# A change to a kernel

A Trainium2 kernel in Tile. Each change is traced through the code before it is run; then its result is given, and at the end why.

## The inputs

From the reference program:

~~~python
D_MODEL = 1024
BATCH = 1
SEQ = 256
DEPTH = 2
CTX_LEN = 256
GRID_W = 64
N_HEADS = 8
N_KV_HEADS = 2
KV_GROUP = N_HEADS // N_KV_HEADS
HEAD_DIM = 128
ATTN_WIDTH = N_HEADS * HEAD_DIM
KV_WIDTH = N_KV_HEADS * HEAD_DIM
ROPE_AXIS_DIM = HEAD_DIM // 2
ROPE_THETA = 10000.0
Q_BLOCK = 128
HYENA_WIDTH = D_MODEL // 2
HYENA_PROJ = 3 * HYENA_WIDTH
SHORT_CONV = 3
FILTER_EMB = 33
FILTER_BANDS = (FILTER_EMB - 1) // 2
FILTER_HIDDEN = 64
FILTER_OUT_GAIN = 0.05
DECAY_TARGET = 1e-2
FAST_DECAY_PCT = 0.3
SLOW_DECAY_PCT = 1.5
N_BRANCHES = 2
GATE_WIDTH = N_BRANCHES * D_MODEL
PROJ_WIDTH = ATTN_WIDTH + 2 * KV_WIDTH + HYENA_PROJ + GATE_WIDTH
PROJ_SPLITS = (ATTN_WIDTH, ATTN_WIDTH + KV_WIDTH, ATTN_WIDTH + 2 * KV_WIDTH,
               ATTN_WIDTH + 2 * KV_WIDTH + HYENA_PROJ)
D_FF = (8 * D_MODEL + 3 * 256 - 1) // (3 * 256) * 256
N_MOD = 6
EPS = 1e-6
DEPTH_2 = 1
MEM_LEN = 256
HEAD_DIM_2 = 64
CONV_CH = D_MODEL // 4
ATTN_HEADS = (3 * D_MODEL // 4) // HEAD_DIM_2
def setup_inputs(seed=0):
    out = dict(first_inputs(seed))
    for name, value in second_inputs(seed + 1).items():
        if name != "x":
            out[name + "_2"] = value
    return out
def setup_inputs(seed=0):
    import zlib
    import numpy as np
    out = dict(_drawn_inputs(seed))
    spreads = {}
    factors = {'q_norm': 8.0,
     'k_norm': 8.0,
     'conv_b': 3.909,
     'mix_norm_g_2': 2.735,
     'conv_dw_b_2': 3.619,
     'conv_ln_g_2': 4.065,
     'conv_ln_b_2': 5.256,
     'conv_out_g_2': 4.342,
     'attn_out_g_2': 4.543,
     'xattn_norm_g_2': 8.0,
     'mem_norm_g_2': 8.0,
     'moe_norm_g_2': 2.698,
     'b_group_2': 4.195,
     'b_router_2': 8.0,
     'final_norm_g_2': 2.848}
    for name, (base, spread) in spreads.items():
        noise = np.random.default_rng([zlib.crc32(name.encode()), seed]).standard_normal(out[name].shape)
        drawn = base * np.exp(spread * noise) if base else spread * noise
        out[name] = jnp.asarray(drawn.astype(out[name].dtype))
    for name, factor in factors.items():
        out[name] = (out[name] * factor).astype(out[name].dtype)
    return out
~~~

## The kernel

This version passes the check below. Parts that the changes do not touch are left out, as marked.

~~~python
import collections
import itertools
import types
import numpy as np
import concourse.bass as bass
import concourse.tile as tile
from concourse import mybir
from concourse.bass import ds
F32 = mybir.dt.float32
F32R = mybir.dt.float32r
BF16 = mybir.dt.bfloat16
I32 = mybir.dt.int32
AF = mybir.ActivationFunctionType
OP = mybir.AluOpType
AX = mybir.AxisListType.X
D = 1024
KC = D // 128
DFF = 2816
FC = DFF // 128
SEQ = 256
TAPS = 31
HEADS2 = 12
MEM_HEADS = 4
# ... lines 24 to 31 stand in the diff
    return a.reshape(-1, 128).T
def _units(w):
    k, n = w.shape
    return np.ascontiguousarray(w.reshape(k // 128, 128, n // 128, 128).transpose(2, 1, 0, 3))
def column_parameters(p):
    parts, at, n = [], {}, 0
    def add(name, block):
        nonlocal n
        at[name] = n
        n += block.shape[1]
        parts.append(block)
# ... lines 43 to 58 left out
    for g in ("mix_norm_g", "xattn_norm_g", "mem_norm_g", "moe_norm_g", "conv_dw_b", "conv_ln_g", "conv_ln_b",
# ... lines 60 to 64 left out
def shape_tables():
# ... lines 66 to 69 left out
    col = (pos % 64).astype(np.float32)
    ang = np.concatenate([row[:, None] * inv, col[:, None] * inv], axis=1).astype(np.float64)
# ... lines 72 to 90 left out
    t["ident"] = np.eye(128, dtype=np.float32)
# ... lines 92 to 104 left out
    t["slots"] = np.tile(np.arange(1, CAP + 1, dtype=np.float32), (128, 1))
# ... lines 106 to 147 left out
        return self
    def __call__(self, *args, **kw):
        return self
    def __enter__(self):
        return self
    def __exit__(self, *args):
        return False
FAR = 1e9
BLOCK = object()
class Part:
    def __init__(self, ap, n=1):
        self.ap, self.left, self.eta, self.scales = ap, n, None, []
    def __getitem__(self, key):
        return self.ap[key]
    @property
    def ready(self):
        return self.left <= 0
    def done(self):
        self.left -= 1
class Timer:
    LAG = 0.12
    EACH = 0.0
    LEAST = 0.107
    LATE = 2.5
    FIX = {"PE": 0.0, "DVE": 0.06, "ACT": 0.1, "POOL": 0.9, "DMA": 0.0}
    PER = {"DVE": 1.04e-3, "ACT": 0.83e-3, "POOL": 2e-3}
# ... lines 174 to 176 left out
    def issue(self, engine, op, aps, kw):
        outs = [aps[0]] + ([kw["accum_out"]] if kw.get("accum_out") is not None else [])
        ins = aps[1:] + [v for k, v in kw.items() if k != "accum_out" and isinstance(v, bass.AP)]
        size = max(int(np.prod(a.shape[1:])) for a in aps)
        if op == "dma_start":
            engine = "DMA"
            start, cost = max(self.free["DMA"], self.free["PE"]), int(np.prod(aps[0].shape)) * 4 / 360e3
        else:
            start = self.free[engine]
            if engine == "PE":
                n = int(np.prod(aps[0].shape[1:]))
                slow = aps[-1].dtype == F32
                cost = n / 2400 * (2 if op == "transpose" or n == 128 else 4 if slow else 1)
                if "tile_position" in kw:
                    cost /= 4
                cost = max(cost, self.LEAST if slow else 0.03) + self.EACH
            else:
                cost = self.FIX[engine] + size * self.PER[engine]
        for a in ins:
            t, e = self.wrote.get(a.name, (0.0, engine))
            start = max(start, t + (self.LAG if e != engine else 0.0))
        for a in outs:
            t, e = self.wrote.get(a.name, (0.0, engine))
            if e != engine:
# ... lines 201 to 204 left out
        end = start + cost
        self.free[engine] = end
        late = self.LATE if engine == "DMA" else 0.0
        for a in ins:
            if self.read.get(a.name, (0.0, engine))[0] <= end:
                self.read[a.name] = (end, engine)
        for a in outs:
            self.wrote[a.name] = (end + late, engine)
    def there(self, x):
        if isinstance(x, float):
            return x
        if isinstance(x, Part):
            if x.ready:
                return max(map(self.there, [x.ap, *x.scales]))
            return FAR if x.eta is None else x.eta
        if not isinstance(x, bass.AP):
            return x() if isinstance(x, types.FunctionType) else 0.0
        return self.wrote.get(x.name, (0.0, ""))[0] + self.LAG
class Engine:
    def __init__(self, timer, engine, name):
        self.timer, self.engine, self.name = timer, engine, name
    def __getattr__(self, op):
        fn, timer, name = getattr(self.engine, op), self.timer, self.name
        def call(*args, **kw):
            aps = [a for a in args if isinstance(a, bass.AP)]
# ... lines 230 to 242 left out
class Stream:
# ... lines 244 to 268 left out
    def run(self):
# ... lines 270 to 275 left out
        while self.split < min(self.loaded, self.pos + self.splits):
            d = self.split - self.pos
            if t.there(self.raw[self.split]) > max(now, t.free["ACT"]) + self.net.SOON or \
# ... lines 279 to 281 left out
    def get(self, *key, unit=True):
        self.seen.append((key, unit))
# ... lines 284 to 303 left out
class Squares:
    def __init__(self, net, T):
        self.net, self.T, self.acc, self.ps = net, T, None, None
        self.adds, self.sums = 6 * T // 512 - 1, 2 * T // 512 + 1
    def add(self, xs, last=False):
        net = self.net
        for x in xs:
            first = not last and self.acc is None
            t = net.wp.tile([128, 512], F32, name="acc", tag="acc", bufs=1) if first else net.tmp()
# ... lines 313 to 328 left out
    def all(self):
        net = self.net
        while self.sums and not net.dry:
# ... lines 332 to 334 left out
        net.flush()
        return self.ps
class Net:
    TOL = 0.15
    EASE = 1.5
    BEHIND = 0.3
    PACE = 1.5
    NEAR = 0.1
    SOON = 0.1
# ... lines 344 to 350 stand in the diff
    def __init__(self, tc, a, at, orders, dbg, stop):
        self.tc, self.a, self.at, self.dbg, self.stop = tc, a, at, dbg, stop
        self.dry = orders is None
        self.timer = Timer()
        self.nc = tc if self.dry else Engines(tc.nc, self.timer)
        self.pending = collections.deque()
        self.fillers, self.bg, self.sums = [], [], []
        self.ahead, self.piece, self.todo = 0, collections.deque(), self.pieces()
        o = orders or [None] * 4
# ... lines 360 to 364 left out
    def u(self, shape, dt=F32):
        return self.wp.tile(shape, dt, name="u", tag="u", bufs=NSLOT)
    def tmp(self, shape=(128, 512), dt=F32):
        return self.wp.tile(list(shape), dt, name="t", tag="t", bufs=NTMP)
    def small(self, n, dt=F32):
        return self.wp.tile([128, n], dt, name="s", tag="s", bufs=24)
    def ps(self, shape=(128, 512), dt=F32):
        return self.pp.tile(list(shape), dt, name="ps", tag="ps", bufs=8)
    def col(self, name, j=0, n=1):
        i = self.at[name] + j
        return self.cols[:, i:i + n]
    def ahead_of(self, n):
        self.W.loads, self.W.splits = n + self.MORE, n
    def defer(self, fn, *deps, engine="DVE"):
        self.pending.append((deps, engine, fn))
    def tick(self):
        t = self.timer
        again = True
        while again:
            again = False
            for _ in range(len(self.pending)):
                deps, engine, fn = self.pending.popleft()
                if all(t.there(d) <= max(t.free["PE"], t.free[engine]) + self.NEAR for d in deps):
                    fn()
                    again = True
                else:
                    self.pending.append((deps, engine, fn))
        for s in self.streams:
            s.run()
        while self.sums and not self.dry and self.stall(self.sums[0][1]) <= self.TOL:
# ... lines 395 to 398 left out
    def when(self, entry):
        return max((self.timer.there(d) for d in entry[0]), default=0.0)
    def first_pending(self):
        return min(map(self.when, self.pending))
# ... lines 403 to 409 left out
    def need(self, part):
        while not (part.ready or self.dry):
            self.force()
    def stall(self, deps):
        return max((self.timer.there(d) for d in deps), default=0.0) - self.timer.free["PE"]
# ... lines 415 to 423 left out
        live = [[g, ()] for g in gens]
# ... lines 425 to 478 left out
    def divide(self, items, parts=(), then=None):
        for hi, _, src, *f in items:
            self.nc.scalar.activation(hi, src, AF.Copy, scale=f[0] if f else 1.0)
# ... lines 482 to 492 left out
        if not self.dry:
            eta = max(t.there(items[-1][0]), t.free["DVE"]) + 1.1e-3 * sum(int(np.prod(i[0].shape[1:])) for i in items)
            for p in parts:
                p.eta = eta
# ... lines 497 to 502 left out
    def gemm(self, keys, xs, T=512, n=None, cuts=None, together=False, stream=None):
        stream = stream or self.W
        m = 512 // T
        cuts = cuts or (0, n or len(xs))
        xs = xs if len(cuts) > 2 else [xs]
        outs = [[] for _ in cuts[1:]]
        def place():
            for out in outs:
                out.append(self.ps().rearrange("p (c t) -> p c t", t=T))
        def one(i, j, k, w, first):
            x = xs[j][k - cuts[j]]
# ... lines 514 to 517 left out
        if together:
            ws = []
            for key in keys:
                ws.append((yield from stream.get(*key)))
            self.ahead_of(self.AFTER)
            for j in range(len(cuts) - 1):
                for k in range(cuts[j], cuts[j + 1]):
                    while len(xs[j]) <= k - cuts[j]:
                        yield BLOCK
                    yield (*[p for w in ws for p in w], xs[j][k - cuts[j]])
# ... lines 528 to 532 left out
        else:
            for i, key in enumerate(keys):
                w = yield from stream.get(*key)
                for j in range(len(cuts) - 1):
                    for k0 in range(cuts[j], cuts[j + 1], 4):
                        ks = range(k0, min(k0 + 4, cuts[j + 1]))
                        while len(xs[j]) <= ks[-1] - cuts[j]:
                            yield BLOCK
                        yield (*w, *[xs[j][k - cuts[j]] for k in ks])
# ... lines 542 to 561 left out
    def chunks(self, n, T, pieces=1):
        parts, tiles = [], []
        for _ in range(n // 2):
            if T > SEQ:
                t = [self.u([128, 2, T], F32R) for _ in range(2)]
                parts += [Part(x, pieces) for x in t]
                tiles.append([(x[:, 0:1], x[:, 1:2]) for x in t])
            else:
                t = self.u([128, 2, 2, T], F32R)
                parts += [Part(t[:, 0], pieces), Part(t[:, 1], pieces)]
                tiles.append([(t[:, :, 0], t[:, :, 1])])
# ... lines 573 to 575 left out
    def transpose(self, out, in_):
        self.nc.tensor.transpose(out, in_, self.ident)
    def token_sums(self, ps, accs, first=True, last=True):
# ... lines 579 to 585 left out
        self.nc.vector.tensor_scalar(v, ps, mul, add, op0=OP.mult, op1=OP.add)
# ... lines 587 to 594 left out
        ps = self.ps()[:, :accs[0].shape[1] // 128]
        self.token_sums(ps, accs)
        return (yield from self.spread_rms(ps, width, eps))
    def spread_rms(self, ps, width, eps=1e-6):
# ... lines 599 to 604 left out
    def modulated(self, xs, rb, gain, shift, out, streams=(0, 1), early=False):
# ... lines 606 to 612 left out
        if early:
            done = [product(x) for x in xs]
            yield
        parts, tiles = self.chunks(KC, T)
        out += parts
        for p, x in enumerate(xs):
            ts = done[p] if early else product(x)
            for c in range(2):
                t = ts[c * len(ts) // 2][:, c % (512 // T), :]
                for i, s in enumerate(streams):
                    o = t[:, i * SEQ:(i + 1) * SEQ]
                    j = 2 * p + c
                    if s or len(streams) == 1 and c:
                        nc.scalar.activation(o, o, AF.Identity, bias=shift(j, s), scale=gain(j, s))
# ... lines 627 to 630 left out
    def norm_gain(self, xs, rb, name, out):
        nc = self.nc
        parts, tiles = self.chunks(2 * len(xs), SEQ)
        out += parts
        for p, x in enumerate(xs):
            t = self.tmps(SEQ)[0]
            for c in range(2):
                nc.vector.scalar_tensor_tensor(t[:, c], x[:, c], self.col(name, 2 * p + c), rb, op0=OP.mult,
# ... lines 639 to 641 left out
    def modulation(self, l, grp):
        nc = self.nc
        ps = None
# ... lines 645 to 660 left out
        nc.scalar.activation(t, ps, AF.Copy)
        yield (t,)
        pt = self.ps()
        for b in range(4):
            self.transpose(pt[:, b * 128:(b + 1) * 128], t[:, b * 128:(b + 1) * 128])
        src = pt.rearrange("p (b i s) -> p i b s", b=4, i=4)[:, :, :, :2]
        m = self.mod[l][:, grp * 16:(grp + 1) * 16, :].rearrange("p (i b) s -> p i b s", b=4)
        bias = self.col(f"b_mod{l}", grp * 16, 16).rearrange("p (i b) -> p i b", b=4)
# ... lines 669 to 671 left out
    def modulation_sums(self, l, grp):
        nc = self.nc
        vectors = (0, 1) if (l, grp) in ((0, 1), (0, 2), (1, 0)) else (0,)
        for half in range(2):
# ... lines 676 to 694 left out
            nc.scalar.activation(t[:n], ps[:n], AF.Copy)
            yield (t,)
            pt = self.ps()
            for b in range(4):
                nc.tensor.transpose(pt[:, b * n:(b + 1) * n], t[:n, b * 128:(b + 1) * 128], self.ident[:n, :n])
            src = pt[:, :4 * n].rearrange("p (b v i s) -> p v i b s", b=4, v=len(vectors), i=2)
            m = self.mod[l][:, grp * 16 + half * 8:grp * 16 + half * 8 + 8, :].rearrange("p (i b) s -> p i b s", b=4)
            bias = self.col(f"b_mod{l}", grp * 16 + half * 8, 8).rearrange("p (i b) -> p i b", b=4)
# ... lines 703 to 705 left out
    def gain_columns(self, l, which, m):
        g = self.cp.tile([128, KC, 2], F32, name=f"g{which}{l}")
        for s in range(1 if (l, which) == (1, "ffn") else 2):
            self.nc.vector.scalar_tensor_tensor(g[:, :, s], self.mod[l][:, m * 8:m * 8 + 8, s], 1.0,
                                                self.col(f"norm_{which}{l}", 0, 8), op0=OP.add, op1=OP.mult)
        return g
    def sin_of(self, ps, i):
        nc = self.nc
        a, n, r = (self.tmp([128, 256]) for _ in range(3))
        nc.vector.tensor_scalar(a, ps, self.col(f"fb{i}"), self.col(f"ff{i}"), op0=OP.add, op1=OP.mult)
# ... lines 716 to 747 left out
    def spectra(self, z, w1, w23):
# ... lines 749 to 759 left out
        for l in range(2):
# ... lines 761 to 776 left out
            for ri, src in ((0, hp), (1, hm)):
                self.K[l].append(self.u([128, 2, 512]))
# ... lines 779 to 781 left out
                for fb in range(2):
# ... lines 783 to 789 left out
                    nc.scalar.activation(self.K[l][ri][:, fb], ps, AF.Copy, scale=1.0 / 256)
# ... lines 791 to 805 left out
    def kv_proj(self, l, streams, kT, V):
# ... lines 807 to 812 left out
        kp, kt = self.chunks(2, 512)
        sq, kg = [], []
        def unit(c):
            w = yield from self.W.get("w_in", l, 8 + c)
            o = None
            for i, xs in enumerate(streams):
                for k0 in range(0, KC, 4):
                    while len(xs) < KC:
                        yield BLOCK
                    yield (*w, *xs[k0:k0 + 4])
                    if o is None:
                        o = self.ps()
                    for k in range(k0, k0 + 4):
                        for p in (*w, xs[k]):
                            self.need(p)
                        self.mm3(o[:, i * T:(i + 1) * T], w[0][:, k, :], w[1][:, k, :], xs[k][:, 0, :T],
                                 xs[k][:, 1, :T], k == 0, k == KC - 1)
            self.background()
            return o
        def turned(c, t):
            pt = self.ps()
            for i in range(4):
                self.transpose(pt[:, i * 128:(i + 1) * 128], t[:, i * 128:(i + 1) * 128])
            cs = slice(c * 128, (c + 1) * 128)
            self.divide([(vs[i][:, 0, cs], vs[i][:, 1, cs], pt[:, i * 128:(i + 1) * 128]) for i in range(4)], vs)
        def scaled(j):
# ... lines 839 to 841 left out
            def one():
# ... lines 843 to 846 left out
                self.divide([(*kt[0][j], kg[j])], [kp[j]])
            self.defer(one, r, engine="PE")
        for j in range(2):
            o = yield from unit(j)
            sq.append(self.tmp())
            kg.append(self.tmp().rearrange("p (c t) -> p c t", c=1))
            nc.scalar.activation(sq[j], o, AF.Square)
            nc.scalar.activation(kg[j][:, 0], o, AF.Copy, scale=self.col(f"k_norm{l}"))
            self.defer(lambda j=j: scaled(j), sq[j], engine="PE")
        for c in range(2):
            o = yield from unit(2 + c)
            t = self.tmp()
            nc.scalar.activation(t, o, AF.Copy)
# ... lines 860 to 862 left out
    def q_proj(self, l, h, g, T, Q, R):
        nc = self.nc
        parts, tiles = self.chunks(4, T)
        Q += parts
        n = T // 128
        for p in range(2):
# ... lines 869 to 873 left out
            for a, b in zip(t, pq):
                nc.scalar.activation(a, b, AF.Copy, scale=self.col(f"q_norm{l}"))
# ... lines 876 to 887 left out
    def softmax(self, ps, n, scale):
        nc = self.nc
        m, nb, sm, rs = ([self.small(1) for _ in ps] for _ in range(4))
        P = [Part(self.tmp()) for _ in ps]
        for i, p in enumerate(ps):
            nc.vector.tensor_reduce(m[i], p[:, :n], axis=AX, op=OP.max)
        for i, p in enumerate(ps):
            nc.vector.scalar_tensor_tensor(nb[i], m[i], -1.0, scale[i], op0=OP.mult, op1=OP.mult)
        for i, p in enumerate(ps):
            nc.scalar.activation(P[i][:, :n], p[:, :n], AF.Exp, bias=nb[i], scale=scale[i], accum_out=sm[i])
        def rest(i):
            nc.vector.reciprocal(rs[i], sm[i])
            P[i].scales.append(self.diagonal(rs[i]))
            P[i].done()
        for i in range(len(ps)):
            if not self.dry:
                P[i].eta = self.timer.there(sm[i]) + 0.8
            self.defer(lambda i=i: rest(i), sm[i])
        return P
    def diagonal(self, col):
        if self.dry:
            return None
        d = self.wp.tile([128, 128], F32, name="dg", tag="dg", bufs=NDIAG)
        self.times(d, self.ident, col)
        return d
    def times(self, out, x, col):
        t = self.timer.free
        if t["ACT"] < t["DVE"]:
            self.nc.scalar.activation(out, x, AF.Copy, scale=col)
        else:
            self.nc.vector.tensor_scalar(out, x, col, None, op0=OP.mult)
    def attention(self, kT, V, Q, R, units):
        nc = self.nc
        def scores(u, hs):
            g, i, k0, nk = u
            q = slice(i * 128, (i + 1) * 128)
            n = nk * 128
            ks = slice(k0 * 128, k0 * 128 + n)
            ps = [self.ps() for _ in hs]
            for hh, p in zip(hs, ps):
                hd = 4 * g + hh
                self.need(Q[hd])
                self.need(kT[g])
                self.mm3(p[:, :n], Q[hd][:, 0, q], Q[hd][:, 1, q], kT[g][:, 0, ks], kT[g][:, 1, ks], True, True)
            return self.softmax(ps, n, [R[4 * g + hh][:, i:i + 1] for hh in hs])
        def turn(P, kt):
            ps = self.ps()
            for hh in range(4):
                self.need(P[hh])
                self.nc.tensor.matmul(ps[:, hh * 128:(hh + 1) * 128], P[hh][:, kt * 128:(kt + 1) * 128],
                                      P[hh].scales[0], start=True, stop=True)
            o = Part(self.u([128, 2, 512], F32R))
            self.divide([(o[:, 0], o[:, 1], ps)], [o])
            return o
        def values(u, ps, part, kt):
            g, i, k0, nk = u
            gs = slice(g * 128, (g + 1) * 128)
            v = V[k0 + kt]
            self.need(v)
            self.need(part)
            self.mm3(ps, v[:, 0, gs], v[:, 1, gs], part[:, 0], part[:, 1], kt == 0, kt == nk - 1)
        def finish(u, ps):
            g, i = u[:2]
            q = slice(i * 128, (i + 1) * 128)
            o = [Q[4 * g + hh] for hh in range(4)]
            self.divide([(o[hh][:, 0, q], o[hh][:, 1, q], ps[:, hh * 128:(hh + 1) * 128]) for hh in range(4)])
        def score_steps(u, hs):
            g = u[0]
            while len(kT) <= g or any(4 * g + hh not in R or not self.known(Q[4 * g + hh]) for hh in hs) or \
                    not self.known(kT[g]):
                yield BLOCK
            yield (kT[g], *[x for hh in hs for x in (Q[4 * g + hh], R[4 * g + hh])])
            return scores(u, hs)
        last = None
        for u in units + [None]:
            P = []
            if u:
                P += yield from score_steps(u, (0, 1))
            if last:
                v, PP = last
                yield PP
                PT = [turn(PP, kt) for kt in range(2)]
            if u:
                P += yield from score_steps(u, (2, 3))
            if last:
                yield PT
                ps = self.ps()
                for kt in range(2):
                    values(v, ps, PT[kt], kt)
                if v[3] > 2:
                    PT = [turn(PP, kt) for kt in range(2, 4)]
                    yield PT
                    for kt in range(2, 4):
                        values(v, ps, PT[kt - 2], kt)
                finish(v, ps)
            last = [u, P]
    def known(self, part):
        return part.ready or part.eta is not None or self.dry
    def short_conv(self, l, ps, c0, out, then=None):
# ... lines 987 to 990 left out
        for p, o, c in each:
            nc.scalar.activation(o, p, AF.Identity, bias=self.col(f"conv_b{l}", c), scale=self.col(f"conv_w1{l}", c))
        def rest():
            for p, o, c in each:
                o = o.rearrange("p (s t) -> p s t", t=SEQ)
                i = p.rearrange("p (s t) -> p s t", t=SEQ)
                nc.vector.scalar_tensor_tensor(o[:, :, 1:], i[:, :, :-1], self.col(f"conv_w0{l}", c), o[:, :, 1:],
                                               op0=OP.mult, op1=OP.add)
                nc.vector.scalar_tensor_tensor(o[:, :, :-1], i[:, :, 1:], self.col(f"conv_w2{l}", c), o[:, :, :-1],
# ... lines 1000 to 1003 left out
    def hy_vx(self, l, h, T, VX):
        pairs = self.pairs(T)
        for p in range(2):
# ... lines 1007 to 1009 left out
            def then(vx=vx, t=t, part=part):
                part.done()
                if part.left == 2:
# ... lines 1013 to 1028 left out
            VX.append(part)
    def hy_x0(self, l, h, T, X0):
        pairs = self.pairs(T)
        for p in range(2):
# ... lines 1033 to 1036 left out
            X0.append(part)
    def hyena(self, l, T, VX, X0, HY):
# ... lines 1039 to 1043 left out
        for s in range(T // SEQ):
            Fh, Fl = yield from self.dft_tables(0, 2 + 2 * l + s, "p (t f) -> p t f", t=2)
            Vt = []
            for t in range(2):
# ... lines 1048 to 1052 left out
                Vt.append(Part(self.u([128, 2, 512], F32R)))
                self.divide([(Vt[t][:, 0], Vt[t][:, 1], ps)], [Vt[t]])
            Y = {}
            for fb in range(2):
                pr = []
                for ri in range(2):
# ... lines 1059 to 1065 left out
                    pr.append(ps)
# ... lines 1067 to 1080 left out
            for p in range(2):
# ... lines 1082 to 1098 left out
                for c in range(2):
                    nc.vector.scalar_tensor_tensor(t[:, c], VX[p][:, c, ts], self.col(f"hyena_bias{l}", 2 * p + c),
# ... lines 1101 to 1105 left out
    def hyena_gated(self, l, h, T, HY, Mh):
        nc = self.nc
        pairs = self.pairs(T)
        for j in range(4):
# ... lines 1110 to 1115 left out
            Mh.append(self.by_tile(next(pairs), T))
# ... lines 1117 to 1119 left out
    def attention_gates(self, l, h, T, G):
        pairs = self.pairs(T)
        for j in range(4):
            pg = yield from self.gemm(self.pair("w_in", l, 12 + j), h, T)
            G.append(self.by_tile(next(pairs), T))
# ... lines 1125 to 1137 left out
    def residual(self, ps, p, T, gate, then=None):
# ... lines 1139 to 1153 left out
    def ffn(self, l, h, T, then):
# ... lines 1155 to 1184 left out
        if l == 0:
            self.finish(self.fillers)
            self.fillers.append([self.memory_keys(2, 4), ()])
# ... lines 1188 to 1195 left out
    def layer(self, l, sums, then, start=()):
# ... lines 1197 to 1204 left out
        if l:
            rb = self.run(self.spread_rms(sums.all(), D))
            norm = self.modulated([x[:, :, :T] for x in self.xp], rb[:, :T], gain, shift, h, (0,))
            g1.append(self.gain_columns(l, "mix", 1))
        else:
# ... lines 1210 to 1223 left out
            g1.append(self.gain_columns(l, "mix", 1))
# ... lines 1225 to 1233 left out
        def narrow():
            yield from self.modulated([x[:, :, T:] for x in self.xp], rb[:, T:], gain, shift, hc, (1,))
            new = [self.u([128, 4, SEQ]) for _ in range(2)]
            for p in range(4):
                x = new[p // 2][:, 2 * (p % 2):2 * (p % 2) + 2]
                nc.scalar.activation(x, self.xp[p][:, :, :T], AF.Copy)
# ... lines 1240 to 1260 left out
        if l == 0:
            self.bg.append([self.memory_norm(), ()])
# ... lines 1263 to 1272 left out
        self.fillers.append([self.memory_values(0, 2) if l else self.memory_keys(0, 2), ()])
# ... lines 1274 to 1282 left out
        if l == 1:
            self.xs = self.xp
# ... lines 1285 to 1292 left out
    def start_second(self):
# ... lines 1294 to 1297 left out
        g = self.col("norm_final", 0, KC)
# ... lines 1299 to 1301 left out
        nc.vector.tensor_mul(self.enter_gain, self.col("norm_final", 0, KC), self.col("mix_norm_g", 0, KC))
        self.tab = self.cp.tile([128, 4, SEQ], F32, name="tab")
        self.identr = self.cp.tile([128, 128], F32R, name="identr")
        nc.scalar.activation(self.identr, self.ident, AF.Copy)
        self.K2, self.V2 = [], []
    def until(self, *parts):
        while not all(self.known(p) for p in parts):
# ... lines 1309 to 1312 left out
    def scaled_pair(self, out, x, gain):
        parts, tiles = self.chunks(2, SEQ)
        hi, lo = tiles[0][0]
        self.divide([(hi[:, c], lo[:, c], x[:, c], gain(c)) for c in range(2)], parts)
        out += parts
    def enter(self, p):
        nc = self.nc
        sq = self.tmps(SEQ)[0]
        nc.scalar.activation(sq, self.xs[p], AF.Square)
        self.scaled_pair(self.h2, self.xs[p], lambda c: self.enter_gain[:, 2 * p + c:2 * p + c + 1])
# ... lines 1323 to 1334 left out
    def enter_scales(self):
# ... lines 1336 to 1350 left out
        nc.scalar.activation(self.tab[:, 2:], pb, AF.Copy)
        tt(self.tab[:, :2], self.tab[:, :2], self.tab[:, 2:3].to_broadcast([128, 2, SEQ]), op=OP.mult)
        self.r12 = r
    def first_norm(self):
        while self.r12 is None:
            yield BLOCK
        for p in range(KC // 2):
            for c in range(2):
                x = self.xs[p][:, c]
                self.nc.vector.scalar_tensor_tensor(x, x, self.col("norm_final", 2 * p + c), self.tab[:, 3],
                                                    op0=OP.mult, op1=OP.mult)
            yield (self.xs[p],)
# ... lines 1363 to 1386 left out
    def turn_pair(self, ps, out, scale=None):
        t = self.tmps(SEQ)[0]
        self.nc.scalar.activation(t, ps, AF.Copy)
        def one():
            pt = self.ps().rearrange("p (k c) -> p k c", k=2)
            for k in range(2):
                for c in range(2):
                    self.transpose(pt[:, k, c * 128:(c + 1) * 128], t[:, c, k * 128:(k + 1) * 128])
            if scale is None:
                self.divide([(out[:, :, 0], out[:, :, 1], pt)], [out])
            else:
                for k in range(2):
                    self.nc.scalar.activation(out[:, k], pt[:, k], AF.Copy, scale=scale[:, k:k + 1])
# ... lines 1400 to 1424 left out
    def memory_values(self, p0, p1):
        for p in range(p0, p1):
            pv = yield from self.gemm(self.pair("w_xv", p), self.mem, SEQ, stream=self.W_mem)
            self.V2.append(Part(self.u([128, 2, 2, SEQ], F32R)))
# ... lines 1429 to 1431 left out
    def softmax_pair(self, ps, scale=None):
        nc = self.nc
        m, nb, sm, rs = (self.small(2) for _ in range(4))
        P = Part(self.tmps(SEQ)[0])
        if scale is None:
            nc.vector.tensor_reduce(nb, ps, axis=AX, op=OP.max, negate=True)
        else:
            nc.vector.tensor_reduce(m, ps, axis=AX, op=OP.max)
            nc.vector.scalar_tensor_tensor(nb, m, -1.0, scale, op0=OP.mult, op1=OP.mult)
        for i in range(2):
            nc.scalar.activation(P[:, i], ps[:, i], AF.Exp, bias=nb[:, i:i + 1],
                                 scale=1.0 if scale is None else scale[:, i:i + 1],
                                 accum_out=sm[:, i:i + 1])
        def rest():
            nc.vector.reciprocal(rs, sm)
            P.scales += [self.diagonal(rs[:, i:i + 1]) for i in range(2)]
            P.done()
        if not self.dry:
            P.eta = self.timer.there(sm) + 0.8
        self.defer(rest, sm)
        return P
    def turn_probs(self, P, o=None):
        self.need(P)
        pt = self.ps().rearrange("p (k q) -> p k q", k=2)
        for k in range(2):
            for i in range(2):
                self.nc.tensor.matmul(pt[:, k, i * 128:(i + 1) * 128], P[:, i, k * 128:(k + 1) * 128], P.scales[i],
                                      start=True, stop=True)
        if o is not None:
            self.nc.scalar.activation(o, pt, AF.Copy)
            return Part(o, 0)
        o = Part(self.u([128, 2, 2, SEQ], F32R))
        self.divide([(o[:, :, 0], o[:, :, 1], pt)], [o])
        return o
    def projections2(self, C, Q, K, V):
        nc = self.nc
        h = self.h2
        cos, sin = (self.tab[:, i:i + 1].to_broadcast([128, 2, SEQ]) for i in range(2))
        pairs = self.pairs(SEQ)
# ... lines 1471 to 1494 left out
        for p in range(3):
# ... lines 1496 to 1500 left out
            V.append(Part(next(pairs)))
# ... lines 1502 to 1504 left out
    def dilated_attention(self, Q, K, V, A, then):
        nc = self.nc
        P, PT, turned = {}, {}, self.pairs(SEQ)
        n = HEADS2 // 2
        for c in range(n + 2):
            if c < n:
# ... lines 1511 to 1518 left out
                for i in range(2):
                    for hh in range(2):
                        rows = slice(64 * hh, 64 * hh + 64)
                        nc.tensor.matmul(ps[hh][:, i], Q[c][rows, i * 128:(i + 1) * 128], K[c][rows], start=False,
                                         stop=True, skip_group_check=True)
                P[c] = [self.softmax_pair(p) for p in ps]
                del ps
            if 0 <= c - 1 < n:
                yield from self.until(*P[c - 1])
                PT[c - 1] = [self.turn_probs(p, next(turned)) for p in P.pop(c - 1)]
            if c >= 2:
# ... lines 1530 to 1533 left out
                pt = PT.pop(g)
                v = V[g // 2]
                ps = self.ps()[:, :SEQ]
                for k in range(2):
                    for hh in range(2):
                        c0 = 64 * (2 * (g % 2) + hh)
                        nc.tensor.matmul(ps[64 * hh:64 * hh + 64], v[:, k, c0:c0 + 64], pt[hh][:, k], start=k == 0,
                                         stop=k == 1, skip_group_check=True)
                nc.scalar.activation(A[g // 2][:, g % 2], ps, AF.Copy)
# ... lines 1543 to 1545 left out
    def conformer(self, C, out):
# ... lines 1547 to 1551 left out
        for t in range(TAPS):
            for c in range(2):
                w = self.col(f"dw{t}", c)
                if t == 0:
                    nc.vector.tensor_scalar(y[:, c], C[:, c, :SEQ], w, self.col("conv_dw_b", c), op0=OP.mult,
# ... lines 1557 to 1561 left out
        pt = self.ps().rearrange("p (i c) -> p i c", i=2)
        for i in range(2):
            for c in range(2):
                self.transpose(pt[:, i, c * 128:(c + 1) * 128], y[:, c, i * 128:(i + 1) * 128])
        d = self.tmps(SEQ)[0]
        mu, var = self.small(2), self.small(2)
        yield (pt,)
        nc.vector.tensor_reduce(mu, pt, axis=AX, op=OP.add)
        nc.vector.tensor_scalar(mu, mu, 1.0 / 256, None, op0=OP.mult)
        for i in range(2):
            nc.vector.tensor_scalar(d[:, i], pt[:, i], mu[:, i:i + 1], None, op0=OP.subtract)
# ... lines 1573 to 1587 left out
        for c in range(2):
            nc.scalar.activation(y[:, c], pb[:, c], AF.Silu, bias=self.col("conv_ln_b", c),
                                 scale=self.col("conv_ln_g", c))
# ... lines 1591 to 1594 left out
    def memory_attention(self, Q, O):
        P, PT = {}, {}
        for hd in range(MEM_HEADS + 2):
            if hd < MEM_HEADS:
# ... lines 1599 to 1607 left out
                P[hd] = self.softmax_pair(ps, self.rx)
            if 0 <= hd - 1 < MEM_HEADS:
                yield from self.until(P[hd - 1])
                PT[hd - 1] = self.turn_probs(P.pop(hd - 1))
            if hd >= 2:
# ... lines 1613 to 1616 left out
                pt = PT.pop(g)
                v = self.V2[g]
                ps = self.ps().rearrange("p (c q) -> p c q", c=2)
                for c in range(2):
                    cs = slice(128 * c, 128 * c + 128)
                    for k in range(2):
                        self.mm3(ps[:, c], v[:, k, 0, cs], v[:, k, 1, cs], pt[:, k, 0], pt[:, k, 1], k == 0, k == 1)
# ... lines 1624 to 1627 left out
    def second(self):
        nc = self.nc
        T = SEQ
        xs = self.xs
# ... lines 1632 to 1636 left out
        self.fillers.append([self.memory_values(2, 4), ()])
# ... lines 1638 to 1641 left out
        def attended(p):
            def one():
                sq.append(self.tmps(T)[0])
                nc.scalar.activation(sq[p], A[p], AF.Square)
                self.scaled_pair(Ma, A[p], lambda c: self.col("attn_out_g", 2 * p + c))
            self.defer(one, A[p], engine="ACT")
        def attention_scales():
            while len(sq) < 3:
                yield BLOCK
            rb = yield from self.rms([s[:, c] for s in sq for c in range(2)], 768)
            nc.scalar.activation(self.tab[:, 3], rb, AF.Copy)
            sq.clear()
            self.ra = self.tab[:, 3:4].to_broadcast([128, 2, SEQ])
        hx, sx = [], Squares(self, T)
        def mixed(p):
            sx.add([xs[p]], last=p == 3)
            self.scaled_pair(hx, xs[p], lambda c: self.col("xattn_norm_g", 2 * p + c))
        def project_mix():
            for p0, n in ((0, 2), (2, 1), (3, 1)):
                keys = [k for p in range(p0, p0 + n) for k in self.pair("w_out2", p)]
                if p0 == 3:
                    self.ahead_of(self.BEFORE)
                pc, pa = yield from self.gemm(keys, [Mc, Ma], T, cuts=(0, 2, 8), together=n > 1)
                while self.ra is None:
                    yield BLOCK
                for i in range(n):
                    t = self.tmps(T)[0]
                    nc.vector.tensor_add(xs[p0 + i], xs[p0 + i], pc[i])
                    nc.vector.tensor_mul(t, pa[i], self.ra)
                    nc.vector.tensor_add(xs[p0 + i], xs[p0 + i], t)
                    self.defer(lambda p=p0 + i: mixed(p), xs[p0 + i], engine="ACT")
# ... lines 1673 to 1684 left out
        def queries():
            if not self.dry:
                self.ahead = self.AHEAD[0]
            for p0, n in ((0, 2), (2, 1), (3, 1)):
# ... lines 1689 to 1691 left out
                pq = yield from self.gemm(keys, hx, T, n=KC, together=n > 1)
# ... lines 1693 to 1696 left out
            hx.clear()
            for p0, n in ((0, 2), (2, 1), (3, 1)):
                if not self.dry:
# ... lines 1700 to 1719 left out
    def pump(self, n):
        if self.dry:
            return
        for name, e, k in itertools.islice(self.todo, max(0, n - len(self.piece))):
# ... lines 1724 to 1734 left out
            self.piece.append(halves)
    def start_moe(self):
# ... lines 1737 to 1741 left out
        self.br, self.ties, self.slots, self.own = (self.room(n) for n in (36, 36, CAP, 4))
# ... lines 1743 to 1749 left out
        nc.vector.tensor_mul(self.wr, self.wr, self.col("moe_norm_g", 0, KC)[:, :, None].to_broadcast([128, KC, 36]))
# ... lines 1751 to 1753 left out
    def leave(self, p):
        nc = self.nc
        x = self.xs[p]
        self.se.add([x], last=p == 3)
        nc.gpsimd.dma_start(self.stash[p], x)
        def rest():
# ... lines 1760 to 1766 left out
            for i in range(2):
                for c in range(2):
                    c0 = (2 * (p % 2) + c) * 128
                    nc.tensor.matmul(self.acc[i][p // 2][:, c0:c0 + 128], x[:, c, i * 128:(i + 1) * 128], self.ident,
# ... lines 1771 to 1777 left out
    def route(self):
# ... lines 1779 to 1783 left out
        for b in range(2):
            for i in range(2):
                nc.scalar.activation(H[i][b][:, 0], self.acc[i][b], AF.Copy, scale=r[:, i:i + 1])
# ... lines 1787 to 1791 left out
        for _ in range(self.WARM):
            nc.tensor.matmul(pp[:, :128], self.ident, self.ident, start=True, stop=True)
# ... lines 1794 to 1860 left out
    def moe(self):
        nc = self.nc
        self.spare = [tuple(self.tab[:, i:i + 2].rearrange("p a b -> p (a b)") for i in (0, 2))]
        self.spare += [(self.tmp(), self.tmp()) for _ in range(self.HALVES)]
        self.pump(self.AHEAD[3])
        if self.dry:
# ... lines 1867 to 1874 left out
        def gather(b):
            for k in range(0, KC, 2):
# ... lines 1877 to 1893 left out
                nc.vector.tensor_scalar(X[b, k], ps[:, 0], self.col("moe_norm_g", k), None, op0=OP.mult)
                nc.scalar.activation(X[b, k + 1], ps[:, 1], AF.Copy, scale=self.col("moe_norm_g", k + 1))
                yield
        def rest():
# ... lines 1898 to 1922 left out
            gain.append(self.u([128, D]))
# ... lines 1924 to 1926 left out
        for g in range(8):
# ... lines 1928 to 1947 left out
            pt = self.ps()
            for f in range(4):
                self.transpose(pt[:, f * 128:(f + 1) * 128], t[:, f * 128:(f + 1) * 128])
            at = self.tmp().rearrange("p (f s) -> p f s", f=4)
            nc.vector.tensor_copy(at, pt.rearrange("p (f s) -> p f s", f=4))
# ... lines 1953 to 1966 left out
            for b in range(2):
                y = self.u([128, 2, 512], F32R)
                nc.scalar.activation(y[:, 0], py[b], AF.Copy, scale=gs[:, g:g + 1])
# ... lines 1970 to 1984 left out
        for i in range(2):
            for b in range(2):
                if b:
                    nc.scalar.activation(o[i][:, b], o[i][:, b], AF.Copy, scale=r[:, i:i + 1])
# ... lines 1989 to 1991 left out
    def overflow(self, acc, r, over, count):
        tc, nc = self.tc, self.nc
        n = nc.values_load(count[0:1, 0:1], min_val=0, max_val=SEQ)
        with tc.If(n > CAP):
# ... lines 1996 to 2001 left out
            for k in range(KC):
                nc.vector.scalar_tensor_tensor(hf[k], hf[k], self.col("moe_norm_g", k), rb,
                                               op0=OP.mult, op1=OP.mult)
            with tc.For_i(0, NE) as e:
# ... lines 2006 to 2015 left out
                col = self.small(2)
                nc.vector.tensor_copy(col.rearrange("p (i o) -> p i o", o=1), over[:, :, ds(e, 1)])
                gate = self.ps()[:, :SEQ]
                self.spread(gate, col)
# ... lines 2020 to 2044 left out
    def program(self):
        tc, a = self.tc, self.a
        with tc.tile_pool(name="const", bufs=1) as self.cp, tc.tile_pool(name="work", bufs=1) as self.wp, \
                tc.tile_pool(name="psum", bufs=1, space=bass.MemoryType.PSUM) as self.pp, \
                tc.tile_pool(name="dram", bufs=1, space=bass.MemoryType.DRAM) as self.dp, tc.manual_schedule():
# ... lines 2050 to 2053 left out
            self.ident = cp.tile([128, 128], F32, name="ident")
            nc.sync.dma_start(self.ident, a["ident"])
# ... lines 2056 to 2064 left out
            nc.scalar.activation(self.cs[:, :, 0], self.col("c", 0, 8), AF.Silu)
            nc.scalar.activation(self.cs[:, :, 1], self.col("c_ctx", 0, 8), AF.Silu)
# ... lines 2067 to 2087 left out
def trace(tc, aps, at, dbg=None, stop=None):
    order = Net(Null(), {k: Null() for k in aps}, at, None, None, None)
    order.program()
    Net(tc, aps, at, [s.seen for s in order.streams], dbg, stop).program()
def kernel(**inputs):
    import concourse.bacc as bacc
    from concourse.bass_utils import run_bass_kernel_spmd
    arrays, at = host_arrays(inputs)
    nc = bacc.Bacc("TRN2", target_bir_lowering=False, num_devices=1, dynamic_dma_scratch_size=2048)
    aps = {n: nc.dram_tensor(n, x.shape, mybir.dt.from_np(x.dtype), kind="ExternalInput").ap()
           for n, x in arrays.items()}
    aps["out"] = nc.dram_tensor("out", (SEQ, D), F32, kind="ExternalOutput").ap()
# ... lines 2100 to 2103 left out
~~~

## The check

Each version is built for the chip and then run in the instruction-level simulator with its race detector on. The run must end, and the outputs must be finite and agree with the reference within bounds. A version can fail by a data race, a semaphore race, a deadlock, NaN or inf, wrong values, a read of memory that it has not written, or a refusal by the build. The simulator fills memory that was never written with NaN and refuses most reads of bytes that still belong to an earlier tile. Tile gives a tile its slot at its first write; tiles of one tag take their slots in the order in which the code first writes them, while other ready work may be reordered; a deadlock over slots is found when the kernel is built. The race detector takes semaphore waits and drains, with what follows from them, as order. Queue order serves between TensorE's matmuls and transposes, except in the row-tile case below; on another engine it does not order a compute instruction's write after an earlier compute instruction's read, whatever the distance. It also counts as data races, when nothing orders them, two engines on one PSUM bank and 32-partition quadrant, reads included; two matmuls from different row tiles of one tiling mode into one bank and quadrant; and two Pool instructions in which different Q7 cores both read or both write the same 16 partitions, the cores being counted from each operand's start partition. A wait on an engine's compute instruction covers its earlier compute instructions. Most reads of SBUF or PSUM bytes last written under another tensor's name are refused, padding included.

## Change 1, to the kernel above

~~~diff
--- before.py
+++ after.py
@@ -24,8 +24,8 @@
 NE = 32
 CAP = 32
 EFF = 512
-NSLOT = 45
-NTMP = 12
+NSLOT = 46
+NTMP = 10
 NDIAG = 8
 def _cols(a):
     a = np.asarray(a).reshape(-1)
@@ -344,7 +344,7 @@
     AFTER = 3
     BEFORE = 4
     MORE = 1
-    HALVES = 2
+    HALVES = 1
     WARM = 24
     GAP = 0.6
     AHEAD = (9, 19, 30, 38, 31, 32)
~~~

### Trace

1. Hunk 1 raises `NSLOT` from 45 to 46, the `bufs` of tag `u`, and lowers `NTMP` from 12 to 10, the `bufs` of tag `t`. Hunk 2 lowers `HALVES` from 2 to 1, the length of the second part of `self.spare` in `moe`. No PSUM tag, explicit semaphore, operand or shape is edited.

2. Space. The large `u` tiles are `[128, 2, 512]` and `[128, D]` fp32 (and `[128, 2, 2, SEQ]`), 2·512·4 = 4096 bytes per partition. A `t` tile is `[128, 512]` fp32, 2048 bytes. Before: 45·4096 + 12·2048 = 184320 + 24576 = 208896. After: 46·4096 + 10·2048 = 188416 + 20480 = 208896. The pools take the same bytes, and both sizes are multiples of 128, so padding adds nothing.

3. `moe` runs `self.spare = [tuple(...)]`, two halves of `self.tab`, then `self.spare += [(self.tmp(), self.tmp()) for _ in range(self.HALVES)]`. Before, this gave 1 + 2 = 3 pairs and held 4 of 12 `t` slots, leaving 8. Now it gives 1 + 1 = 2 pairs and holds 2 of 10, again leaving 8. The expert phase has the same number of temporaries as before: `t`, `at` and the rest keep their room.

4. Does the weight prefetch run out of places? `self.pump(self.AHEAD[3])` asks for 38 pieces. One spare pair of 2·2048 bytes has gone, and one `u` slot of 4096 bytes has come. If a piece fills either a `u` tile or a pair, as the pair shape suggests, the total is unchanged at 45 + 3 = 46 + 2 = 48. The body of `pump` (lines 1724 to 1734) is left out. A list shorter by one is indexed by no printed constant.

5. Before `moe` the `t` tag really loses two slots, so live counts matter there. Attention: `softmax` makes `P = [Part(self.tmp()) for _ in ps]`, two per `score_steps`. First trip: 2 + 2 = 4 tiles. Middle trip: `PP` holds 4, the new unit adds 2, `turn` reads all of `PP` for kt 0 and 1, then 2 more arrive: 8 live if `v[3] > 2`, since kt 2 and 3 read `PP` after the second pair. With two key blocks the first four are already finished, and 4 remain. The last trip adds none. Peak 8 of 10 leaves two for work interleaved with it.

6. Could such interleaved work make 11? `q_proj` has a pair `t`, and `kv_proj` holds `sq` and `kg`, two each, plus `t`: 6 at most. `kT` and `V` precede the attention that reads them (`while len(kT) <= g`), so the `kg` tiles of the heads used are consumed by `divide` before their scores. The interleaving itself (lines 425 to 478) is left out, so an exact maximum cannot be formed.

7. `modulated` with `early`: `done = [product(x) for x in xs]` for four pairs. At T = 512 the index `ts[c * len(ts) // 2]` fits two tiles per pair, hence 8 live across the `yield`. `modulation` adds one `t`, making 9. `sin_of` takes three; if its chain ran inside that same yield the count would be 11. The caller's lines 1210 to 1223 and the order of `spectra` are left out, so the overlap is not shown.

8. Second block. `dilated_attention` holds `P[c]` and `P[c - 1]`, 2 + 2 tiles, with `PT` in `u` pairs. `attended` adds up to three `sq` before `sq.clear()`. By the printed allocations the conformer adds `d` and perhaps one square; that of `y` is left out. That gives about 9 without `y`, and `project_mix` waits on `self.ra` before making its `t`. Tight against 10, yet not over it by printed lines.

9. An eleventh tile is not by itself a cycle. Its writer waits until any one of the tiles that hold the slots is released; a cycle needs the release of every one of them to depend on, or stand behind, that write. Readers such as the TensorE `turn` matmuls can still proceed on their own queue once the diagonals exist.

10. Races and stale reads: the releases and waits of a recycled `t` slot are generated from the accesses, so fewer slots mean more waits, not fewer. No tile name changes and no read moves before its write. Arithmetic is the same.

11. Weighing: bytes and moe-phase slots balance exactly. The riskiest place is the pre-moe peak of `t`, with deadlock at build as the only plausible failure; printed counts of 8 to 9 stay within 10. The forecast is a pass, with real doubt over the hidden interleaving.

Verdict before the run: it passes the check (chance of passing: 56 in 100).

### Result

The version deadlocked.

~~~text
DeadlockException: Deadlock detected!
Tile t_287 (needed by I-289, InstTensorTensor from kernel.py::232) is waiting for a slot of tag 't' (without tag= or offset=, a tile's tag is its name) of pool 'work' (bufs=10); all of that tag's slots are held by t_206, t_220, t_221, t_224, t_225, t_228, t_229, t_232, t_233, t_286.
If the tiles on a line above must be live at the same time, raise bufs= for their tag or give some of them another tag.
  line 2100, in kernel: with tile.TileContext(nc) as tc:
~~~

## Why change 1 failed

Another version passed the same check. Against the failing version (the hunks that bear on the fault; 7 others are left out):

~~~diff
--- before.py
+++ after.py
@@ -25,8 +25,7 @@
 CAP = 32
 EFF = 512
 NSLOT = 46
-NTMP = 10
-NDIAG = 8
+NTMP = 12
 def _cols(a):
     a = np.asarray(a).reshape(-1)
     return a.reshape(-1, 128).T
@@ -344,7 +343,7 @@
     AFTER = 3
     BEFORE = 4
     MORE = 1
-    HALVES = 1
+    HALVES = 2
     WARM = 24
     GAP = 0.6
     AHEAD = (9, 19, 30, 38, 31, 32)
@@ -897,19 +896,13 @@
             nc.scalar.activation(P[i][:, :n], p[:, :n], AF.Exp, bias=nb[i], scale=scale[i], accum_out=sm[i])
         def rest(i):
             nc.vector.reciprocal(rs[i], sm[i])
-            P[i].scales.append(self.diagonal(rs[i]))
+            self.times(P[i][:, :n], P[i][:, :n], rs[i])
             P[i].done()
         for i in range(len(ps)):
             if not self.dry:
                 P[i].eta = self.timer.there(sm[i]) + 0.8
             self.defer(lambda i=i: rest(i), sm[i])
         return P
-    def diagonal(self, col):
-        if self.dry:
-            return None
-        d = self.wp.tile([128, 128], F32, name="dg", tag="dg", bufs=NDIAG)
-        self.times(d, self.ident, col)
-        return d
     def times(self, out, x, col):
         t = self.timer.free
         if t["ACT"] < t["DVE"]:
~~~

Tag `t` has ten slots after `NTMP = 10`, and this stretch of code needs at least eleven. The message counts them: t_206, four pairs (t_220/t_221, t_224/t_225, t_228/t_229, t_232/t_233) and t_286 hold all ten. t_287, first written by I-289, is the eleventh.

The four pairs are likely `done = [product(x) for x in xs]` in `modulated` with `early`: at T = 512, four chunk pairs with two tiles each, kept across the bare `yield`. The message does not say which calls own t_206, t_286 and t_287. I-289 cannot start until one of the ten tiles is released. Likely the releasing reads stand behind I-289 or depend on it, because `program` runs under `tc.manual_schedule()`. With twelve slots, t_287 gets its own place.

The repair line is `NTMP = 12`, which cures the shortage. `HALVES = 2` restores the spare pair in `moe`, which belongs to a later phase. Removing `NDIAG = 8` and `diagonal` pays for the slots: 8 × 512 bytes = 4096, which is two `t` slots, while `NSLOT` stays 46. The rule, that a first write waits for a free slot and that a slot cycle is found at build, comes from the check and the message.

On a chip. The build stops while the instructions are being ordered, so no program exists and nothing reaches a chip.

The trace in hindsight. Step 7 likely stood at the place and stopped short. It counted eight tiles from `done = [product(x) for x in xs]`, added one for `modulation`, even named eleven as possible with `sin_of` (8 + 3; with the tile of `modulation` it is 12), and then left the overlap open, so that step 11 treated nine as the peak. Step 6 also miscounts: its own list, 2 + 2 + 2 + 1, comes to 7, not 6. The message shows at least eleven tiles needed together, the eleventh written by a TensorTensor instruction. Which calls add the other three is not named.

Step 9's general rule, that an eleventh tile alone is not a cycle, is sound, but its use was false: it excused an eleventh tile through the TensorE `turn` matmuls, which have no part in the early `done` tiles, the likely holders. Those wait for `gain(j, s)` and `shift(j, s)` before their later reads. `tc.manual_schedule()` was never visited, so the order of the code was not weighed against the slot wait.

Step 3's balance, 12 − 4 = 10 − 2 = 8, is right but covers only `moe`; the two slots lost everywhere earlier had no compensation. Step 11 then let that balance and the incomplete peaks of "8 to 9" carry the verdict. The printed eight tiles against ten, with other work between, already called for a lower chance of passing.

To carry over. When a change lowers `bufs` of a shared tag and balances it in one phase, count the live tiles in every other phase, above all tiles held across a `yield`. Under a manual schedule, ask whether the tile that waits stands before the reads that would free a slot.
